# A change to a kernel

A Trainium2 kernel in Tile for eight cores. Each change is traced through the code before it is run; then its result is given, and at the end why.

## The inputs

From the reference program:

~~~python
D_MODEL = 1024
BATCH = 1
SEQ = 1024
DEPTH = 1
N_META = 16
CHUNK = 64
PAD_FRONT = CHUNK - N_META
N_BRANCH = 3
BRANCH_WIDTH = D_MODEL
NORM_EPS = 1e-6
DT_MIN = 0.001
DT_MAX = 0.1
SSD_HEAD_DIM = 64
SSD_HEADS = BRANCH_WIDTH // SSD_HEAD_DIM
SSD_WIDTH = SSD_HEADS * SSD_HEAD_DIM
SSD_GROUPS = 2
SSD_STATE = 128
SSD_CONV = 4
SSD_XBC = SSD_WIDTH + 2 * SSD_GROUPS * SSD_STATE
SC_WIDTH = BRANCH_WIDTH
SC_CONV = 3
DN_HEAD_DIM = 128
DN_HEADS = BRANCH_WIDTH // DN_HEAD_DIM
DN_WIDTH = DN_HEADS * DN_HEAD_DIM
DN_CONV = 4
IN_SIZES = (
    SSD_WIDTH,
    SSD_XBC,
    SSD_HEADS,
    SC_WIDTH,
    SC_WIDTH,
    SC_WIDTH,
    SC_WIDTH,
    3 * DN_WIDTH,
    DN_WIDTH,
    DN_HEADS,
    DN_HEADS,
    N_BRANCH * D_MODEL,
)
IN_WIDTH = sum(IN_SIZES)
kernel_name = "hybrid_ssd_shortconv_gdn_block"
_first_inputs = setup_float32
_narrow_inputs = setup_float32
~~~

The reference program's inputs, by name, type and shape, before any split over the cores:

~~~text
x: bfloat16 [1, 1024, 1024]
meta_tokens: bfloat16 [16, 1024]
norm_pre: bfloat16 [1, 1024]
norm_post: bfloat16 [1, 1024]
w_in: bfloat16 [1, 1024, 13856]
ssd_conv_w: bfloat16 [1, 4, 1536]
ssd_conv_b: bfloat16 [1, 1536]
ssd_dt_bias: bfloat16 [1, 16]
ssd_a_log: bfloat16 [1, 16]
ssd_d: bfloat16 [1, 16]
ssd_norm: bfloat16 [1, 1024]
sc_conv_w: bfloat16 [1, 3, 1024]
dn_conv_w: bfloat16 [1, 4, 3072]
dn_dt_bias: bfloat16 [1, 8]
dn_a_log: bfloat16 [1, 8]
dn_norm: bfloat16 [1, 128]
w_branch: bfloat16 [1, 3, 1024, 1024]
w_out: bfloat16 [1, 1024, 1024]
~~~

## The kernel

This version passes the check below. Parts that the changes do not touch are left out, as marked.

~~~python
import ml_dtypes
import numpy as np
from concourse import bass, mybir
F32 = mybir.dt.float32
BF = mybir.dt.bfloat16
ACT = mybir.ActivationFunctionType
OP = mybir.AluOpType
GROUPS = [list(range(8))]
C = 104
NC_ = 5
PT = C * NC_
OWN = PT // 8
HB = 4 * OWN
D = 1024
EPS = 1e-6
NCH = 2 * NC_
LEVELS = [1, 2, 4, 8, 16, 32, 64]
OFF = dict(z=0, x=1024, B=2048, C=2304, dt=2560, scb=2576, scc=3600, sch=4624, scg=5648,
           q=6672, k=7696, v=8720, dnz=9744, b=10768, a=10776, gate=10784)
def input_shard_spec():
    return {}
def _consts():
# ... lines 23 to 25 left out
    lev = []
# ... lines 27 to 29 left out
    lev = np.stack(lev, axis=1).astype(np.float32)
# ... lines 31 to 36 left out
def kernel(tc, ins, outs):
# ... lines 38 to 48 left out
    pid = nc.sync.partition_id()
# ... lines 50 to 53 left out
    with tc.sbuf_pool(name="big", bufs=1) as big, tc.sbuf_pool(name="cst", bufs=1) as cst, \
            tc.sbuf_pool(name="wk", bufs=2) as wk, \
            tc.psum_pool(name="psA", bufs=2) as psA, tc.psum_pool(name="psG", bufs=4) as psG:
        def ctile(shape, dt, name):
            return cst.tile(shape, dt, name=name)
        def pg(shape, dt=F32):
            return psG.tile(shape, dt, name="g", tag="g")
        XG, WB0, WB1, WB2, WO, SM = 16384, 33024, 49408, 65792, 82176, 98560
        def btile(shape, dt, name, off):
            return big.tile(shape, dt, name=name, offset=off)
# ... lines 64 to 68 left out
        ident = ctile([128, 128], BF, "ident")
# ... lines 70 to 83 left out
        slots.update({nm: 2048 * i for i, nm in enumerate(("scc", "sch", "scb", "scg", "g0", "g1", "g2"))})
        def load_w(nm, col, after=None):
            wt[nm] = btile([128, 8, 128], BF, f"w_{nm}", slots[nm])
            if after is not None:
                nc.vector.tensor_copy(wt[nm][:, 0, 0:1], after)
            nc.sync.dma_start(out=wt[nm][:], in_=w_in[0, :, bass.ds(col, 128)].rearrange("(k p) c -> p k c", p=128))
        for nm in ("k", "q"):
# ... lines 91 to 94 left out
        nrow = 0
        for nm, src, col in (("k", "dn_conv_w", pid * 128 + 1024), ("q", "dn_conv_w", pid * 128),
                             ("v", "dn_conv_w", pid * 128 + 2048), ("x", "ssd_conv_w", pid * 128),
                             ("B", "ssd_conv_w", grp * 128 + 1024), ("C", "ssd_conv_w", grp * 128 + 1280),
                             ("s", "sc_conv_w", pid * 128)):
            kk = 3 if nm == "s" else 4
            row[nm] = [nrow, kk]
            nc.sync.dma_start(out=cwr[nrow:nrow + kk, :], in_=ins[src][0, :, bass.ds(col, 128)])
            nrow += kk
            if nm in ("x", "B", "C"):
                nc.sync.dma_start(out=cwr[nrow:nrow + 1, :], in_=ins["ssd_conv_b"][0:1, bass.ds(col, 128)])
                nrow += 1
                row[nm][1] += 1
        onesb = ctile([128, 128], BF, "onesb")
        nc.vector.memset(onesb[:], 1.0)
        onesf = ctile([C, 128], F32, "onesf")
        nc.vector.memset(onesf[:], 1.0)
        ones = ctile([128, HB], BF, "ones")
        nc.vector.memset(ones[:], 1.0)
        mhalf = ctile([128, 2, OWN], F32, "mhalf")
        nc.gpsimd.memset(mhalf[:], -0.5)
        R96 = ctile([96, C], BF, "R96")
        nc.gpsimd.memset(R96[:], 0.0)
        nc.gpsimd.tensor_scalar(mt[:], mt[:], flag[:, 0:1], 1.0, OP.mult, OP.mult)
        nc.vector.tensor_scalar(xa[:], xa[:], flag[:, 1:2], None, OP.mult)
        nc.vector.tensor_tensor(xo[0][0:16, :], mt[:], xa[:], OP.add)
        xg = [btile([128, 8, 8, OWN], BF, f"xg{p}", XG + 8320 * p) for p in range(2)]
        xs = [ctile([128, 8, OWN], BF, f"xs{p}") for p in range(2)]
        with tc.collective(replica_groups=GROUPS, shared_outs=[xg[0][:], xg[1][:]], sems=2) as cc:
            for p in range(2):
                xn = btile([OWN, D], BF, f"xn{p}", WO + 4096 + 2048 * p)
                ss = wk.tile([OWN, 1], F32, name="ssx", tag="ssx")
                nc.scalar.activation(xn[:], xo[p][:], ACT.Square, accum_out=ss[:])
                nc.vector.tensor_scalar(ss[:], ss[:], 1.0 / D, EPS, OP.mult, OP.add)
                rs = wk.tile([OWN, 1], F32, name="rsx", tag="rsx")
                nc.gpsimd.tensor_tensor(rs[:], ss[:], mhalf[0:OWN, 0, 0:1], OP.pow)
                nc.vector.tensor_scalar(xn[:], xo[p][:], rs[:], None, OP.mult)
                pt = pg([128, 8, OWN + 1], BF)
                for k in range(8):
                    nc.tensor.transpose(pt[:, k, 0:OWN], xn[:, 128 * k:128 * k + 128], ident[0:OWN, 0:OWN])
                nc.vector.tensor_tensor(xs[p][:], pt[:, :, 0:OWN],
                                        gpre[:].unsqueeze(2).to_broadcast([128, 8, OWN]), OP.mult)
                cc.remote_dma_broadcast_einops(xg[p][:].rearrange("p r k t -> p r (k t)"),
                                               xs[p][:].rearrange("p k t -> p (k t)"),
                                               remote_sem=cc.sems[p], repeat="R p c -> S p R c")
                cc.wait_inc(cc.sems[p], 16, acquire=[xg[p][:]])
        pw = psA.tile([128, 512], F32, name="pa", tag="pa")
        for i in range(16):
            nc.tensor.matmul(pw[:], lhsT=onesb[:], rhs=xs[0][:].rearrange("p k t -> p (k t)")[:, 0:512],
                             start=True, stop=True)
        load_w("v", pid * 128 + OFF["v"], xs[1][:, 0, 0:1])
        wsm = ctile([128, 8, 128], BF, "wsm")
        nc.gpsimd.memset(wsm[:], 0.0)
        for c0, col, n in ((0, pid * 2 + OFF["dt"], 2), (2, pid + OFF["a"], 1), (3, pid + OFF["b"], 1)):
            nc.sync.dma_start(out=wsm[:, :, c0:c0 + n],
                              in_=w_in[0, :, bass.ds(col, n)].rearrange("(k p) c -> p k c", p=128))
        identf = ctile([128, 128], F32, "identf")
        m2 = ctile([C, 2, C], BF, "m2")
        lev = ctile([C, len(LEVELS), C], BF, "lev")
        sel = ctile([96, 30], BF, "sel")
        tri = ctile([C, C], F32, "tri")
        load_w("x", pid * 128 + OFF["x"])
        bias3 = ctile([128, 3], BF, "bias3")
        alog3 = ctile([128, 3], BF, "alog3")
        for t, sname, dname in ((bias3, "ssd_dt_bias", "dn_dt_bias"), (alog3, "ssd_a_log", "dn_a_log")):
            nc.sync.dma_start(out=t[:, 0:2], in_=ins[sname][0:1, bass.ds(pid * 2, 2)].to_broadcast([128, 2]))
            nc.sync.dma_start(out=t[:, 2:3], in_=ins[dname][0:1, bass.ds(pid, 1)].to_broadcast([128, 1]))
        nc.sync.dma_start(out=identf[:], in_=t_identf[:, :])
        nc.sync.dma_start(out=tri[:], in_=t_tri[:, :])
# ... lines 164 to 176 left out
        for nm in ("dnz", "z"):
            load_w(nm, pid * 128 + OFF[nm])
        npost = ctile([128, D], BF, "npost")
        nc.sync.dma_start(out=npost[:], in_=ins["norm_post"][0:1, :].to_broadcast([128, D]))
        nc.gpsimd.tensor_scalar(npost[:], npost[:], 0.5, 1.0, OP.mult, OP.mult)
        wb = [None] * 3
        def load_big(nm, src, off):
            t = btile([128, 8, D], BF, nm, off)
            for hf in range(4):
                nc.sync.dma_start(out=t[:, 2 * hf:2 * hf + 2, :],
                                  in_=src[256 * hf:256 * hf + 256, :].rearrange("(k p) c -> p k c", p=128))
            return t
        def load_wb(n, off):
            wb[n] = load_big(f"wb{n}", ins["w_branch"][0, n], off)
        load_wb(1, WB1)
        load_wb(0, WB0)
        load_wb(2, WB2)
        wo = load_big("wo", ins["w_out"][0], WO)
        pcw = pg([128, 32], BF)
        nc.tensor.transpose(pcw[:], cwr[:], ident[0:32, 0:32])
        cwf = ctile([128, 32], F32, "cwf")
        nc.vector.tensor_scalar(cwf[:], pcw[:], 0.5, None, OP.mult)
        dg = {}
        for nm, (r0, kk) in row.items():
            t = ctile([128, kk, 128], BF, f"dg_{nm}")
            for k in range(kk):
                nc.vector.tensor_scalar(t[:, k, :], ident[:], cwf[:, r0 + k:r0 + k + 1], None, OP.mult)
            dg[nm] = t
        def pa():
            return psA.tile([128, HB], F32, name="pa", tag="pa")
        def proj(nm, p):
            ps = [pa(), pa()]
            w = wsm if nm == "sm" else wt[nm]
            for k in range(8):
                for h in range(2):
                    nc.tensor.matmul(ps[h][:], lhsT=w[:, k, :], rhs=xg[p][:, 4 * h:4 * h + 4, k, :],
                                     start=k == 0, stop=k == 7)
            return ps
        hist = {}
        halo = {}
        def newhist(nm):
            hl = 2 if nm == "s" else 3
            t = wk.tile([128, 3 + HB], BF, name="hist", tag="hist", bufs=6)
            if nm not in halo:
                halo[nm] = ctile([128, 3], BF, f"halo_{nm}")
                nc.vector.memset(halo[nm][:], 0.0)
            nc.gpsimd.tensor_copy(t[:, 0:hl], halo[nm][:, 0:hl])
            hist[nm] = t
            return t[:, hl:hl + HB]
        def sethalo(nm):
            hl = 2 if nm == "s" else 3
            nc.gpsimd.tensor_copy(halo[nm][:, 0:hl], hist[nm][:, HB:HB + hl])
        kq = ctile([128, 2, 2 * PT], BF, "kq")
        post = {"k": kq[:, 0, :], "q": kq[:, 1, :]}
        for nm in ("v", "x", "B", "C"):
            post[nm] = ctile([128, 2 * PT], BF, f"p_{nm}")[:]
        def conv(nm, hs):
            hl = 2 if nm == "s" else 3
            ps = [pa(), pa()]
            kk = row[nm][1]
            for k in range(kk):
                for h in range(2):
                    nc.tensor.matmul(ps[h][:], lhsT=dg[nm][:, k, :], rhs=hs[h][:, k:k + HB] if k <= hl else ones[:],
                                     start=k == 0, stop=k == kk - 1)
            return ps
        def silu(o, ps, scale):
            th = wk.tile([128, HB], BF, name="th", tag="th", bufs=3)
            nc.scalar.activation(th[:], ps[:], ACT.Tanh, scale=scale)
            nc.vector.scalar_tensor_tensor(o, th[:], 1.0, ps[:], OP.add, OP.mult)
        def convproj(nm, p):
            ps = proj(nm, p)
            hs = []
            for h in range(2):
                nc.scalar.activation(newhist(nm), ps[h][:], ACT.Copy)
                sethalo(nm)
                hs.append(hist[nm])
            def second():
                pc = conv(nm, hs)
                for h in range(2):
                    t0 = p * PT + h * HB
                    silu(post[nm][:, t0:t0 + HB], pc[h], 1.0)
            return second
        zz = {}
        def zproj(nm, p):
            ps = proj(nm, p)
            zz[nm] = wk.tile([128, PT], BF, name=f"zz_{nm}", tag=f"zz_{nm}", bufs=1)
            for h in range(2):
                silu(zz[nm][:, h * HB:h * HB + HB], ps[h], 0.5)
        yb = {nm: [ctile([128, PT], BF, f"y_{nm}{p}") for p in range(2)] for nm in ("ssd", "dn")}
        gs = [None, None]
        def newgs(p):
            gs[p] = wk.tile([128, 8, 4, OWN], BF, name="gs", tag="gs", bufs=1)
        def gates(n, p):
            ps = proj(f"g{n}", p)
            for h in range(2):
                nc.scalar.activation(gs[p][:, 4 * h:4 * h + 4, n, :], ps[h][:].rearrange("p (r t) -> p r t", t=OWN),
                                     ACT.Tanh, scale=0.5)
        def scproj(p):
            csb, bsb, hs = [], [], []
            def scc():
                ps = proj("scc", p)
                for h in range(2):
                    t = wk.tile([128, HB], BF, name="csb", tag="csb")
                    nc.scalar.activation(t[:], ps[h][:], ACT.Copy)
                    csb.append(t)
            def sch():
                ps = proj("sch", p)
                for h in range(2):
                    nc.vector.tensor_tensor(newhist("s"), ps[h][:], csb[h][:], OP.mult)
                    sethalo("s")
                    hs.append(hist["s"])
            def scb():
                ps = proj("scb", p)
                for h in range(2):
                    t = wk.tile([128, HB], BF, name="bsb", tag="bsb")
                    nc.scalar.activation(t[:], ps[h][:], ACT.Copy)
                    bsb.append(t)
            def scs():
                pc = conv("s", hs)
                for h in range(2):
                    nc.vector.tensor_tensor(csb[h][:], pc[h][:], bsb[h][:], OP.mult)
            def scg():
                ps = proj("scg", p)
                for h in range(2):
                    silu(bsb[h][:], ps[h], 0.5)
                    nc.gpsimd.tensor_tensor(gs[p][:, 4 * h:4 * h + 4, 3, :],
                                            csb[h][:].rearrange("p (r t) -> p r t", t=OWN),
                                            bsb[h][:].rearrange("p (r t) -> p r t", t=OWN), OP.mult)
            return [scc, sch, scb, scs, scg]
        rkk = [ctile([C, NC_, 2], F32, f"rkk{p}") for p in range(2)]
        nrm = [ctile([C, NC_, 2], F32, f"nrm{p}") for p in range(2)]
        s2 = [ctile([C, NC_, 2], F32, f"s2{p}") for p in range(2)]
        br = [ctile([C, NC_], F32, f"br{p}") for p in range(2)]
        br2 = [ctile([C, NC_], F32, f"br2{p}") for p in range(2)]
        ek = [ctile([C, NC_], F32, f"ek{p}") for p in range(2)]
        ec = [ctile([C, NC_], F32, f"ec{p}") for p in range(2)]
        dt2 = [ctile([C, NC_, 2], F32, f"dt2{p}") for p in range(2)]
        def prep(p):
            tl = slice(p * PT, (p + 1) * PT)
            cs = slice(p * NC_, (p + 1) * NC_)
            sq = btile([128, 2, PT], BF, f"sq{p}", SM + 4160)
            nc.gpsimd.tensor_tensor(sq[:], kq[:, :, tl], kq[:, :, tl], OP.mult)
            ps = pg([C, NC_, 2])
            for c in range(NC_):
                t0 = c * C
                for i in range(2):
                    nc.tensor.matmul(ps[:, c, i:i + 1], lhsT=sq[:, i, t0:t0 + C], rhs=onesb[:, 0:1],
                                     start=True, stop=True, skip_group_check=True)
            nc.vector.tensor_scalar(s2[p][:], ps[:], EPS, None, OP.add)
            s2f = s2[p][:].rearrange("p c i -> p (c i)")
            nc.gpsimd.tensor_tensor(rkk[p][:].rearrange("p c i -> p (c i)"), s2f, mhalf[0:C, 0, 0:10], OP.pow)
            nc.vector.tensor_tensor(nrm[p][:], s2[p][:], rkk[p][:], OP.mult)
            rk = rkk[p][:, :, 0]
            nc.gpsimd.tensor_tensor(br[p][:], beta[:, cs], rk, OP.mult)
            nc.gpsimd.tensor_tensor(br2[p][:], br[p][:], rk, OP.mult)
            nc.gpsimd.tensor_tensor(ek[p][:], erem[:, cs, 2], rk, OP.mult)
            nc.vector.tensor_scalar(ec[p][:], s2[p][:, :, 1], 128.0 * EPS, None, OP.mult)
            nc.gpsimd.tensor_copy(dt2[p][:], sp[:, cs, 0:2])
        S = {}
        st = {}
        def chunk_prep(p, c):
            g = p * NC_ + c
            t0 = g * C
            tl = slice(t0, t0 + C)
            d = st[g] = {}
            pt = pg([C, 4, 128], BF)
            for i, nm in enumerate(("k", "v", "x", "B")):
                nc.tensor.transpose(pt[:, i, :], post[nm][:, tl], ident[:])
            R2 = wk.tile([C, 256], BF, name="R2", tag="R2", bufs=5)
            kd = wk.tile([C, 128], BF, name="kd", tag="kd", bufs=5)
            xc = wk.tile([C, 2, 64], BF, name="xc", tag="xc", bufs=5)
            xd = wk.tile([C, 2, 64], BF, name="xd", tag="xd", bufs=5)
            bt = wk.tile([C, 128], BF, name="bt", tag="bt", bufs=5)
            nc.vector.tensor_scalar(R2[:, 0:128], pt[:, 1, :], nrm[p][:, c, 0:1], None, OP.mult)
            nc.scalar.activation(R2[:, 128:256], pt[:, 0, :], ACT.Copy, scale=necg[:, g:g + 1])
            nc.scalar.activation(kd[:], pt[:, 0, :], ACT.Copy, scale=ek[p][:, c:c + 1])
            nc.vector.tensor_tensor(xc[:], pt[:, 2, :].rearrange("p (h e) -> p h e", h=2),
                                    dt2[p][:, c, :].unsqueeze(2).to_broadcast([C, 2, 64]), OP.mult)
            nc.scalar.activation(bt[:], pt[:, 3, :], ACT.Copy)
            nc.gpsimd.tensor_tensor(xd[:], xc[:], erem[:, g, 0:2].unsqueeze(2).to_broadcast([C, 2, 64]), OP.mult)
            pb = pg([128, 3, C])
            for i in range(3):
                nc.tensor.matmul(pb[:, i, :], lhsT=sel[:, 3 * g + i:3 * g + i + 1].to_broadcast([96, 128]), rhs=R96[:], start=i == 0, stop=False,
                                 skip_group_check=True)
            ea = wk.tile([128, 3, C], BF, name="ea", tag="ea", bufs=2)
            nc.scalar.activation(ea[:], pb[:], ACT.Exp)
            nc.tensor.matmul(pb[0:C], lhsT=ident[0:C, 0:C], rhs=m2[:, 1, :].unsqueeze(1).to_broadcast([C, 3, C]),
                             start=False, stop=True, skip_group_check=True)
            dec = wk.tile([C, 3, C], BF, name="dec", tag="dec", bufs=2)
            for i in range(3):
                nc.scalar.activation(dec[:, i, :], pb[0:C, i, :], ACT.Exp, bias=ncum[:, g, i:i + 1])
            qe = wk.tile([128, C], BF, name="qe", tag="qe", bufs=5)
            nc.gpsimd.tensor_tensor(qe[:], post["q"][:, tl], ea[:, 2, :], OP.mult)
            ce = wk.tile([128, 2, C], BF, name="ce", tag="ce", bufs=5)
            nc.gpsimd.tensor_tensor(ce[:], post["C"][:, tl].unsqueeze(1).to_broadcast([128, 2, C]), ea[:, 0:2, :], OP.mult)
            dm = wk.tile([C, C], BF, name="dm", tag="dm", bufs=2)
            nc.gpsimd.tensor_tensor(dm[:], dec[:, 2, :], m2[:, 0, :], OP.mult)
            pk = pg([C, 3, C])
            nc.tensor.matmul(pk[:, 0:2, :], lhsT=post["k"][:, tl], rhs=kq[:, :, tl], start=True, stop=True)
            nc.tensor.matmul(pk[:, 2, :], lhsT=post["B"][:, tl], rhs=post["C"][:, tl], start=True, stop=True)
            LT = wk.tile([C, C], BF, name="LT", tag="LT", bufs=5)
            QK = wk.tile([C, C], BF, name="QK", tag="QK", bufs=5)
            nc.vector.scalar_tensor_tensor(LT[:], pk[:, 0, :], br2[p][:, c:c + 1], dm[:], OP.mult, OP.mult)
            nc.vector.scalar_tensor_tensor(QK[:], pk[:, 1, :], rkk[p][:, c, 0:1], dec[:, 2, :], OP.mult, OP.mult)
            ml = wk.tile([C, 2, C], BF, name="ml", tag="ml", bufs=5)
            nc.vector.tensor_tensor(ml[:], dec[:, 0:2, :], pk[:, 2, :].unsqueeze(1).to_broadcast([C, 2, C]), OP.mult)
            d.update(R2=R2, kd=kd, xc=xc, xd=xd, bt=bt, qe=qe, ce=ce, LT=LT, QK=QK, ml=ml)
        def inverse(gs):
            n = len(gs)
            X = XT = None
            for i, b in enumerate(LEVELS):
                lastl = i == len(LEVELS) - 1
                pT = pg([C, n, C])
                for j, g in enumerate(gs):
                    nc.tensor.matmul(pT[:, j, :], lhsT=st[g]["LT"][:], rhs=ident[0:C, 0:C] if X is None else X[:, j, :],
                                     start=j == 0, stop=False, skip_group_check=True)
                    nc.tensor.matmul(pT[:, j, :], lhsT=ident[0:C, 0:C], rhs=ident[0:C, 0:C],
                                     start=False, stop=True, skip_group_check=True)
                T = wk.tile([C, n, C], BF, name="T", tag="T", bufs=3)
                nc.vector.tensor_tensor(T[:], pT[:], lev[:, i, :].unsqueeze(1).to_broadcast([C, n, C]), OP.mult)
                pXT = pg([C, n, C])
                for j, g in enumerate(gs):
                    nc.tensor.matmul(pXT[:, j, :], lhsT=T[:, j, :], rhs=ident[0:C, 0:C] if X is None else XT[:, j, :],
                                     start=True, stop=True, skip_group_check=True)
                if X is None:
                    Xn = T
                elif not lastl:
                    pX = pg([C, n, C])
                    for j, g in enumerate(gs):
                        nc.tensor.matmul(pX[:, j, :], lhsT=XT[:, j, :], rhs=T[:, j, :],
                                         start=True, stop=True, skip_group_check=True)
                    Xn = wk.tile([C, n, C], BF, name="X", tag="X", bufs=3)
                    nc.vector.tensor_copy(Xn[:], pX[:])
                XTn = wk.tile([C, n, C], BF, name="XT", tag="XT", bufs=4)
                nc.scalar.activation(XTn[:], pXT[:], ACT.Copy)
                X, XT = Xn, XTn
            for j, g in enumerate(gs):
                st[g]["XT"] = XT[:, j, :]
        def chunk_gdn(p, c):
            g = p * NC_ + c
            t0 = g * C
            d = st[g]
            pu = pg([C, 256])
            nc.tensor.matmul(pu[:], lhsT=d["XT"], rhs=d["R2"][:], start=True, stop=True)
            uw = wk.tile([C, 256], BF, name="uw", tag="uw", bufs=4)
            nc.vector.tensor_scalar(uw[:], pu[:], br[p][:, c:c + 1], None, OP.mult)
            pgp = pg([128, 256])
            nc.tensor.matmul(pgp[:, 0:128], lhsT=uw[:, 128:256], rhs=d["kd"][:], start=True, stop=True)
            nc.tensor.matmul(pgp[:, 128:128 + C], lhsT=uw[:, 128:256], rhs=d["QK"][:], start=True, stop=True)
            GT = wk.tile([128, 128], BF, name="GT", tag="GT", bufs=4)
            nc.scalar.activation(GT[:], pgp[:, 0:128], ACT.Copy)
            PTt = wk.tile([128, C], BF, name="PTt", tag="PTt", bufs=4)
            nc.vector.tensor_tensor(PTt[:], pgp[:, 128:128 + C], d["qe"][:], OP.add)
            first = "b" not in S
            ps = pg([128, 128])
            nc.tensor.matmul(ps[:], lhsT=d["kd"][:], rhs=uw[:, 0:128], start=True, stop=first)
            Sb_old = S.get("b")
            if not first:
                nc.tensor.matmul(ps[:], lhsT=GT[:], rhs=Sb_old[:], start=False, stop=True)
            Sb = wk.tile([128, 128], BF, name="Sb", tag="Sb", bufs=3)
            Sf = wk.tile([128, 128], F32, name="Sf", tag="Sf", bufs=3)
            if first:
                nc.vector.tensor_copy(Sb[:], ps[:])
                nc.vector.tensor_copy(Sf[:], ps[:])
            else:
                nc.vector.scalar_tensor_tensor(Sb[:], S["f"][:], etot[:, g, 2:3], ps[:], OP.mult, OP.add)
                nc.vector.scalar_tensor_tensor(Sf[:], S["f"][:], etot[:, g, 2:3], ps[:], OP.mult, OP.add)
            S["b"], S["f"] = Sb, Sf
            po = pg([C, 128])
            nc.tensor.matmul(po[:], lhsT=d["QK"][:], rhs=uw[:, 0:128], start=True, stop=first)
            if not first:
                nc.tensor.matmul(po[:], lhsT=PTt[:], rhs=Sb_old[:], start=False, stop=True)
            junk = wk.tile([C, 128], BF, name="junko", tag="junko")
            ss = wk.tile([C, 1], F32, name="sso", tag="sso", bufs=4)
            nc.scalar.activation(junk[:], po[:], ACT.Square, accum_out=ss[:])
            nc.gpsimd.tensor_scalar(ss[:], ss[:], 1.0 / 128, ec[p][:, c:c + 1], OP.mult, OP.add)
            f = wk.tile([C, 1], F32, name="fo", tag="fo", bufs=4)
            nc.gpsimd.tensor_tensor(f[:], ss[:], mhalf[0:C, 0, 0:1], OP.pow)
            on = wk.tile([C, 128], BF, name="on", tag="on")
            nc.vector.tensor_scalar(on[:], po[:], f[:], None, OP.mult)
            pt = pg([128, C], BF)
            nc.tensor.transpose(pt[:], on[:], ident[0:C, 0:C])
            nc.vector.scalar_tensor_tensor(yb["dn"][p][:, c * C:c * C + C], pt[:], dnh[:], zz["dnz"][:, c * C:c * C + C],
                                           OP.mult, OP.mult)
        def chunk_ssd(p, c):
            g = p * NC_ + c
            t0 = g * C
            d = st[g]
            py = pg([128, C])
            first = "hb" not in S
            for h in range(2):
                hs = slice(64 * h, 64 * h + 64)
                nc.tensor.matmul(py[hs, :], lhsT=d["xc"][:, h, :], rhs=d["ml"][:, h, :], start=True, stop=first,
                                 skip_group_check=True)
                if not first:
                    nc.tensor.matmul(py[hs, :], lhsT=S["hb"][:, hs], rhs=d["ce"][:, h, :], start=False, stop=True,
                                     skip_group_check=True)
            if g < NCH - 1:
                ps = pg([128, 128])
                nc.tensor.matmul(ps[:], lhsT=d["bt"][:], rhs=d["xd"][:].rearrange("p h e -> p (h e)"),
                                 start=True, stop=True)
                hf = wk.tile([128, 128], F32, name="hf", tag="hf", bufs=3)
                hb = wk.tile([128, 128], BF, name="hb", tag="hb", bufs=3)
                if first:
                    nc.vector.tensor_copy(hf[:], ps[:])
                else:
                    for h in range(2):
                        hs = slice(64 * h, 64 * h + 64)
                        nc.vector.scalar_tensor_tensor(hf[:, hs], S["hf"][:, hs], etot[:, g, h:h + 1], ps[:, hs],
                                                       OP.mult, OP.add)
                nc.gpsimd.tensor_copy(hb[:], hf[:])
                S["hb"], S["hf"] = hb, hf
            yv = wk.tile([128, C], BF, name="yv", tag="yv")
            nc.vector.scalar_tensor_tensor(yv[:], post["x"][:, t0:t0 + C], dvf[:], py[:], OP.mult, OP.add)
            nc.vector.tensor_tensor(yb["ssd"][p][:, c * C:c * C + C], yv[:], zz["z"][:, c * C:c * C + C], OP.mult)
        dnh = ctile([128, 1], F32, "dnh")
        nc.gpsimd.tensor_scalar(dnh[:], dnw[:], 0.5, 1.0, OP.mult, OP.mult)
# ... lines 494 to 497 left out
        def a2a(nm, p):
            src = gs[p][:].rearrange("p s n t -> p (s n t)") if nm == "gs" else yb[nm][p][:]
            n = 4 if nm == "gs" else 1
            o = wk.tile([128, 8, n * OWN], BF, name=f"r_{nm}", tag=f"r_{nm}", bufs=2 if nm == "gs" else 1)
            with tc.collective(replica_groups=GROUPS, shared_outs=[o[:]], sems=1) as cc:
                inc = cc.remote_dma_broadcast_einops(o[:], src, remote_sem=cc.sems[0],
                                                     rearrange="R p (S t) -> S p R t")
                cc.wait_inc(cc.sems[0], inc, acquire=[o[:]])
            return o[:].rearrange("p r (n t) -> p r n t", n=n)
        def ssd_norm(r4):
            r = r4[:, :, 0, :]
            q = wk.tile([128, 8, OWN], BF, name="sqs", tag="sqs", bufs=1)
            nc.gpsimd.tensor_tensor(q[:], r, r, OP.mult)
            ps = pg([OWN, 2])
            for j in range(8):
                nc.tensor.matmul(ps[:, j // 4:j // 4 + 1], lhsT=q[:, j, :], rhs=onesb[:, 0:1],
                                 start=j == 0, stop=j % 4 == 3, skip_group_check=True)
            v = wk.tile([OWN, 2], F32, name="rsv", tag="rsv", bufs=1)
            nc.vector.tensor_scalar(v[:], ps[:], 1.0 / 2048, EPS, OP.mult, OP.add)
            rs = wk.tile([OWN, 2], F32, name="rss", tag="rss", bufs=1)
            nc.gpsimd.tensor_tensor(rs[:], v[:], mhalf[0:OWN, 0, 0:2], OP.pow)
            rd = wk.tile([OWN, 2, OWN], F32, name="rd", tag="rd", bufs=1)
            for gI in range(2):
                nc.vector.tensor_scalar(rd[:, gI, :], identf[0:OWN, 0:OWN], rs[:, gI:gI + 1], None, OP.mult)
            pr = pg([128, 2, OWN])
            nc.tensor.matmul(pr[:], lhsT=onesf[0:OWN, :], rhs=rd[:], start=True, stop=True)
            o = wk.tile([128, 8, OWN], BF, name="yns", tag="yns", bufs=1)
            for j in range(8):
                nc.vector.scalar_tensor_tensor(o[:, j, :], r[:, j, :], snh[:, j:j + 1], pr[:, j // 4, :],
                                               OP.mult, OP.mult)
            return o[:]
        def branch(n, p, y, gr, acc):
            if n == 2:
                o = btile([128, 8, OWN], BF, f"mg{p}", SM + 6208)
            else:
                o = acc if acc is not None else btile([128, 8, OWN], F32, f"acc{p}", SM + 4096)
            for mh in range(2):
                ps = pg([128, 4, OWN])
                for m in range(4):
                    mm = 4 * mh + m
                    for r in range(8):
                        nc.tensor.matmul(ps[:, m, :], lhsT=wb[n][:, r, mm * 128:mm * 128 + 128], rhs=y[:, r, :],
                                         start=m == 0 and r == 0, stop=r == 7, skip_group_check=True)
                ms = slice(4 * mh, 4 * mh + 4)
                if acc is None:
                    nc.vector.scalar_tensor_tensor(o[:, ms, :], gr[:, ms, n, :], 1.0, ps[:], OP.add, OP.mult)
                else:
                    tmp = wk.tile([128, 4, OWN], F32, name="btmp", tag="btmp", bufs=1)
                    nc.vector.scalar_tensor_tensor(tmp[:], gr[:, ms, n, :], 1.0, ps[:], OP.add, OP.mult)
                    nc.vector.tensor_tensor(o[:, ms, :], tmp[:], acc[:, ms, :], OP.add)
            return o
        og = [None, None]
        def final(p, merged):
            res = btile([OWN, D], BF, f"res{p}", SM)
            ssf = wk.tile([OWN, 2], F32, name="ssf", tag="ssf")
            pos = []
            for hf in range(2):
                po = psG.tile([OWN, 512], F32, name="g", tag="g")
                for m in range(8):
                    nc.tensor.matmul(po[:], lhsT=merged[:, m, :], rhs=wo[:, m, 512 * hf:512 * hf + 512],
                                     start=m == 0, stop=m == 7)
                junk = btile([OWN, 512], BF, f"junk{p}{hf}", SM + 2048 + 1024 * hf)
                nc.scalar.activation(junk[:], po[:], ACT.Square, accum_out=ssf[:, hf:hf + 1])
                pos.append(po)
            s1 = wk.tile([OWN, 1], F32, name="s1", tag="s1")
            nc.vector.tensor_tensor(s1[:], ssf[:, 0:1], ssf[:, 1:2], OP.add)
            nc.vector.tensor_scalar(s1[:], s1[:], 0.25 / D, EPS, OP.mult, OP.add)
            rs = wk.tile([OWN, 1], F32, name="rsf", tag="rsf")
            nc.gpsimd.tensor_tensor(rs[:], s1[:], mhalf[0:OWN, 0, 0:1], OP.pow)
            for hf in range(2):
                cs = slice(512 * hf, 512 * hf + 512)
                tmp = btile([OWN, 512], F32, f"rtmp{p}{hf}", SM + 2048)
                nc.vector.scalar_tensor_tensor(tmp[:], pos[hf][:], rs[:], npost[0:OWN, cs], OP.mult, OP.mult)
                nc.vector.tensor_tensor(res[:, cs], tmp[:], xo[p][:, cs], OP.add)
            o = btile([OWN, 8, D], BF, f"og{p}", 0)
            with tc.collective(replica_groups=GROUPS, shared_outs=[o[:]], sems=1) as cc:
                inc = cc.remote_dma_broadcast_einops(o[:], res[:], remote_sem=cc.sems[0], repeat="R p c -> S p R c")
                cc.wait_inc(cc.sems[0], inc, acquire=[o[:]])
            if p == 0:
                nc.sync.dma_start(out=out_d[0:OWN - 16, :], in_=o[16:OWN, 0, :])
                nc.sync.dma_start(out=out_d[OWN - 16:PT - 16, :].rearrange("(r t) d -> t r d", t=OWN), in_=o[:, 1:8, :])
            else:
                nc.sync.dma_start(out=out_d[PT - 16:2 * PT - 16, :].rearrange("(r t) d -> t r d", t=OWN), in_=o[:])
        def pipeline(items):
            pending = None
            for it in items:
                nxt = it()
                if pending is not None:
                    pending()
                pending = nxt
            if pending is not None:
                pending()
        def cp(nm, p):
            return lambda: convproj(nm, p)
        def zp(nm, p):
            return lambda: zproj(nm, p)
        raw = ctile([C, NCH, 4], F32, "raw")
        pst = pg([C, NCH, 4])
        def smallproj(p):
            smr = btile([4, PT], F32, f"smr{p}", SM + 2080 * p)
            ps = proj("sm", p)
            for h in range(2):
                nc.vector.tensor_copy(smr[:, h * HB:h * HB + HB], ps[h][0:4, :])
            def second():
                for c in range(NC_):
                    nc.tensor.transpose(pst[:, p * NC_ + c, :], smr[:, c * C:c * C + C], identf[0:4, 0:4])
            return second
        pipeline([cp("k", 0), cp("q", 0), lambda: smallproj(0), lambda: smallproj(1),
                  cp("v", 0), cp("x", 0), cp("B", 0), cp("C", 0), zp("dnz", 0), zp("z", 0)])
        nc.vector.tensor_copy(raw[:], pst[:])
        t1 = ctile([C, NCH, 3], F32, "t1")
        nc.vector.tensor_tensor(t1[:], raw[:, :, 0:3], bias3[0:C, :].unsqueeze(1).to_broadcast([C, NCH, 3]), OP.add)
        ab = ctile([C, NCH, 3], F32, "ab")
        nc.vector.scalar_tensor_tensor(ab[:], t1[:], -1.0, t1[:], OP.mult, OP.max)
# ... lines 612 to 617 left out
        da = ctile([C, NCH, 3], F32, "da")
        nc.vector.scalar_tensor_tensor(da[:], sp[:], -1.0, nea[0:C, :].unsqueeze(1).to_broadcast([C, NCH, 3]),
                                       OP.mult, OP.mult)
        daf = da[:].rearrange("p c i -> p (c i)")
        psc = pg([128, 2, 32])
        nc.tensor.matmul(psc[0:C, 0, 0:30], lhsT=tri[:], rhs=daf, start=True, stop=True)
        nc.tensor.matmul(psc[:, 1, 0:30], lhsT=onesf[:], rhs=daf, start=True, stop=True)
# ... lines 625 to 638 left out
        nc.scalar.activation(necg[:], cum[:, :, 2], ACT.Exp)
        nc.vector.tensor_scalar(necg[:], necg[:], -1.0, None, OP.mult)
        beta = ctile([C, NCH], F32, "beta")
        nc.scalar.activation(beta[:], raw[:, :, 3], ACT.Tanh, scale=0.5)
        nc.vector.tensor_scalar(beta[:], beta[:], 0.5, 0.5, OP.mult, OP.add)
        psr = pg([32, C])
        nc.tensor.transpose(psr[0:30, :], cumf, identf[0:C, 0:C])
        r1 = ctile([30, C], F32, "r1")
# ... lines 647 to 651 left out
        nc.vector.tensor_copy(lo[:], r1[:])
        nc.vector.tensor_tensor(r2[:], r1[:], lo[:], OP.subtract)
        nc.vector.tensor_copy(R96[64:94, :], r2[:])
        def recurrences(p, cs):
            for c in cs:
                chunk_prep(p, c)
            inverse([p * NC_ + c for c in cs])
            for c in cs:
                chunk_gdn(p, c)
                chunk_ssd(p, c)
        rec = {}
        prep(0)
        recurrences(0, (0, 1, 2))
        recurrences(0, (3, 4))
        rec["ssd", 0] = a2a("ssd", 0)
        rec["dn", 0] = a2a("dn", 0)
        pipeline([cp(nm, 1) for nm in ("k", "q", "v", "x", "B", "C")] + [zp("dnz", 1), zp("z", 1)])
        for nm in ("scc", "sch", "scb", "scg"):
            load_w(nm, pid * 128 + OFF[nm])
        for n in range(3):
            load_w(f"g{n}", pid * 128 + OFF["gate"] + n * D)
        prep(1)
        recurrences(1, (0, 1, 2))
        recurrences(1, (3, 4))
        for p in range(2):
            newgs(p)
            pipeline(scproj(p) + [lambda n=n: gates(n, p) for n in range(3)])
            rec["gs", p] = a2a("gs", p)
        for p in range(2):
            if p == 1:
                rec["ssd", 1] = a2a("ssd", 1)
                rec["dn", 1] = a2a("dn", 1)
            gr = rec["gs", p]
            acc = branch(1, p, gr[:, :, 3, :], gr, None)
            acc = branch(0, p, ssd_norm(rec["ssd", p]), gr, acc)
            final(p, branch(2, p, rec["dn", p][:, :, 0, :], gr, acc))
~~~

## The check

Each version is built for the chip and then run in the instruction-level simulator with its race detector on. The run must end, and the outputs must be finite and agree with the reference within bounds. A version can fail by a data race, a semaphore race, a deadlock, NaN or inf, wrong values, a read of memory that it has not written, or a refusal by the build. The simulator fills memory that was never written with NaN and refuses most reads of bytes that still belong to an earlier tile. Tile gives a tile its slot at its first write; tiles of one tag take their slots in the order in which the code first writes them, while other ready work may be reordered; a deadlock over slots is found when the kernel is built.

## Change 1, to the kernel above

~~~diff
--- before.py
+++ after.py
@@ -105,13 +105,12 @@
                 nc.sync.dma_start(out=cwr[nrow:nrow + 1, :], in_=ins["ssd_conv_b"][0:1, bass.ds(col, 128)])
                 nrow += 1
                 row[nm][1] += 1
-        onesb = ctile([128, 128], BF, "onesb")
-        nc.vector.memset(onesb[:], 1.0)
         onesf = ctile([C, 128], F32, "onesf")
         nc.vector.memset(onesf[:], 1.0)
         ones = ctile([128, HB], BF, "ones")
         nc.vector.memset(ones[:], 1.0)
-        mhalf = ctile([128, 2, OWN], F32, "mhalf")
+        onesb = ones[:, 0:128]
+        mhalf = ctile([128, 1, 16], F32, "mhalf")
         nc.gpsimd.memset(mhalf[:], -0.5)
         R96 = ctile([96, C], BF, "R96")
         nc.gpsimd.memset(R96[:], 0.0)
@@ -120,7 +119,13 @@
         nc.vector.tensor_tensor(xo[0][0:16, :], mt[:], xa[:], OP.add)
         xg = [btile([128, 8, 8, OWN], BF, f"xg{p}", XG + 8320 * p) for p in range(2)]
         xs = [ctile([128, 8, OWN], BF, f"xs{p}") for p in range(2)]
-        with tc.collective(replica_groups=GROUPS, shared_outs=[xg[0][:], xg[1][:]], sems=2) as cc:
+        r_in = {(nm, p): ctile([128, 8, n * OWN], BF, f"r_{nm}{p}")
+                for nm, n in (("gs", 4), ("ssd", 1), ("dn", 1)) for p in range(2)}
+        lanes = list(r_in)
+        blk = tc.collective(replica_groups=GROUPS,
+                            shared_outs=[xg[0][:], xg[1][:]] + [t[:] for t in r_in.values()], sems=8)
+        cc = blk.__enter__()
+        if True:
             for p in range(2):
                 xn = btile([OWN, D], BF, f"xn{p}", WO + 4096 + 2048 * p)
                 ss = wk.tile([OWN, 1], F32, name="ssx", tag="ssx")
@@ -140,10 +145,10 @@
                 cc.wait_inc(cc.sems[p], 16, acquire=[xg[p][:]])
         pw = psA.tile([128, 512], F32, name="pa", tag="pa")
         for i in range(16):
-            nc.tensor.matmul(pw[:], lhsT=onesb[:], rhs=xs[0][:].rearrange("p k t -> p (k t)")[:, 0:512],
+            nc.tensor.matmul(pw[:], lhsT=onesb, rhs=xs[0][:].rearrange("p k t -> p (k t)")[:, 0:512],
                              start=True, stop=True)
         load_w("v", pid * 128 + OFF["v"], xs[1][:, 0, 0:1])
-        wsm = ctile([128, 8, 128], BF, "wsm")
+        wsm = btile([128, 8, 128], BF, "wsm", WO + 8192)
         nc.gpsimd.memset(wsm[:], 0.0)
         for c0, col, n in ((0, pid * 2 + OFF["dt"], 2), (2, pid + OFF["a"], 1), (3, pid + OFF["b"], 1)):
             nc.sync.dma_start(out=wsm[:, :, c0:c0 + n],
@@ -191,7 +196,6 @@
         load_wb(1, WB1)
         load_wb(0, WB0)
         load_wb(2, WB2)
-        wo = load_big("wo", ins["w_out"][0], WO)
         pcw = pg([128, 32], BF)
         nc.tensor.transpose(pcw[:], cwr[:], ident[0:32, 0:32])
         cwf = ctile([128, 32], F32, "cwf")
@@ -313,7 +317,6 @@
         dt2 = [ctile([C, NC_, 2], F32, f"dt2{p}") for p in range(2)]
         def prep(p):
             tl = slice(p * PT, (p + 1) * PT)
-            cs = slice(p * NC_, (p + 1) * NC_)
             sq = btile([128, 2, PT], BF, f"sq{p}", SM + 4160)
             nc.gpsimd.tensor_tensor(sq[:], kq[:, :, tl], kq[:, :, tl], OP.mult)
             ps = pg([C, NC_, 2])
@@ -326,6 +329,8 @@
             s2f = s2[p][:].rearrange("p c i -> p (c i)")
             nc.gpsimd.tensor_tensor(rkk[p][:].rearrange("p c i -> p (c i)"), s2f, mhalf[0:C, 0, 0:10], OP.pow)
             nc.vector.tensor_tensor(nrm[p][:], s2[p][:], rkk[p][:], OP.mult)
+        def prep_b(p):
+            cs = slice(p * NC_, (p + 1) * NC_)
             rk = rkk[p][:, :, 0]
             nc.gpsimd.tensor_tensor(br[p][:], beta[:, cs], rk, OP.mult)
             nc.gpsimd.tensor_tensor(br2[p][:], br[p][:], rk, OP.mult)
@@ -381,37 +386,45 @@
             ml = wk.tile([C, 2, C], BF, name="ml", tag="ml", bufs=5)
             nc.vector.tensor_tensor(ml[:], dec[:, 0:2, :], pk[:, 2, :].unsqueeze(1).to_broadcast([C, 2, C]), OP.mult)
             d.update(R2=R2, kd=kd, xc=xc, xd=xd, bt=bt, qe=qe, ce=ce, LT=LT, QK=QK, ml=ml)
-        def inverse(gs):
-            n = len(gs)
-            X = XT = None
+        def inverse(batches):
+            X = [None] * len(batches)
+            XT = [None] * len(batches)
+            idc = ident[0:C, 0:C]
             for i, b in enumerate(LEVELS):
                 lastl = i == len(LEVELS) - 1
-                pT = pg([C, n, C])
-                for j, g in enumerate(gs):
-                    nc.tensor.matmul(pT[:, j, :], lhsT=st[g]["LT"][:], rhs=ident[0:C, 0:C] if X is None else X[:, j, :],
-                                     start=j == 0, stop=False, skip_group_check=True)
-                    nc.tensor.matmul(pT[:, j, :], lhsT=ident[0:C, 0:C], rhs=ident[0:C, 0:C],
-                                     start=False, stop=True, skip_group_check=True)
-                T = wk.tile([C, n, C], BF, name="T", tag="T", bufs=3)
-                nc.vector.tensor_tensor(T[:], pT[:], lev[:, i, :].unsqueeze(1).to_broadcast([C, n, C]), OP.mult)
-                pXT = pg([C, n, C])
-                for j, g in enumerate(gs):
-                    nc.tensor.matmul(pXT[:, j, :], lhsT=T[:, j, :], rhs=ident[0:C, 0:C] if X is None else XT[:, j, :],
-                                     start=True, stop=True, skip_group_check=True)
-                if X is None:
-                    Xn = T
-                elif not lastl:
-                    pX = pg([C, n, C])
-                    for j, g in enumerate(gs):
-                        nc.tensor.matmul(pX[:, j, :], lhsT=XT[:, j, :], rhs=T[:, j, :],
+                T = []
+                for q, gs_ in enumerate(batches):
+                    n = len(gs_)
+                    pT = pg([C, n, C])
+                    nc.tensor.matmul(pT[:], lhsT=idc, rhs=idc.unsqueeze(1).to_broadcast([C, n, C]), start=True,
+                                     stop=False, skip_group_check=True)
+                    for j, g in enumerate(gs_):
+                        nc.tensor.matmul(pT[:, j, :], lhsT=st[g]["LT"][:], rhs=idc if X[q] is None else X[q][:, j, :],
+                                         start=False, stop=True, skip_group_check=True)
+                    t = wk.tile([C, n, C], BF, name="T", tag="T", bufs=3)
+                    nc.vector.tensor_tensor(t[:], pT[:], lev[:, i, :].unsqueeze(1).to_broadcast([C, n, C]), OP.mult)
+                    T.append(t)
+                for q, gs_ in enumerate(batches):
+                    n = len(gs_)
+                    pXT = pg([C, n, C])
+                    for j, g in enumerate(gs_):
+                        nc.tensor.matmul(pXT[:, j, :], lhsT=T[q][:, j, :], rhs=idc if X[q] is None else XT[q][:, j, :],
                                          start=True, stop=True, skip_group_check=True)
-                    Xn = wk.tile([C, n, C], BF, name="X", tag="X", bufs=3)
-                    nc.vector.tensor_copy(Xn[:], pX[:])
-                XTn = wk.tile([C, n, C], BF, name="XT", tag="XT", bufs=4)
-                nc.scalar.activation(XTn[:], pXT[:], ACT.Copy)
-                X, XT = Xn, XTn
-            for j, g in enumerate(gs):
-                st[g]["XT"] = XT[:, j, :]
+                    Xn = T[q]
+                    if X[q] is not None and not lastl:
+                        pX = pg([C, n, C])
+                        for j, g in enumerate(gs_):
+                            nc.tensor.matmul(pX[:, j, :], lhsT=XT[q][:, j, :], rhs=T[q][:, j, :],
+                                             start=True, stop=True, skip_group_check=True)
+                        Xn = wk.tile([C, n, C], BF, name="X", tag="X", bufs=4)
+                        nc.vector.tensor_copy(Xn[:], pX[:])
+                    XTn = wk.tile([C, n, C], BF, name="XT", tag="XT", bufs=4)
+                    nc.scalar.activation(XTn[:], pXT[:], ACT.Copy)
+                    X[q], XT[q] = Xn, XTn
+                yield
+            for q, gs_ in enumerate(batches):
+                for j, g in enumerate(gs_):
+                    st[g]["XT"] = XT[q][:, j, :]
         def chunk_gdn(p, c):
             g = p * NC_ + c
             t0 = g * C
@@ -498,11 +511,9 @@
         def a2a(nm, p):
             src = gs[p][:].rearrange("p s n t -> p (s n t)") if nm == "gs" else yb[nm][p][:]
             n = 4 if nm == "gs" else 1
-            o = wk.tile([128, 8, n * OWN], BF, name=f"r_{nm}", tag=f"r_{nm}", bufs=2 if nm == "gs" else 1)
-            with tc.collective(replica_groups=GROUPS, shared_outs=[o[:]], sems=1) as cc:
-                inc = cc.remote_dma_broadcast_einops(o[:], src, remote_sem=cc.sems[0],
-                                                     rearrange="R p (S t) -> S p R t")
-                cc.wait_inc(cc.sems[0], inc, acquire=[o[:]])
+            o, sem = r_in[nm, p], cc.sems[2 + lanes.index((nm, p))]
+            inc = cc.remote_dma_broadcast_einops(o[:], src, remote_sem=sem, rearrange="R p (S t) -> S p R t")
+            cc.wait_inc(sem, inc, acquire=[o[:]])
             return o[:].rearrange("p r (n t) -> p r n t", n=n)
         def ssd_norm(r4):
             r = r4[:, :, 0, :]
@@ -546,7 +557,6 @@
                     nc.vector.scalar_tensor_tensor(tmp[:], gr[:, ms, n, :], 1.0, ps[:], OP.add, OP.mult)
                     nc.vector.tensor_tensor(o[:, ms, :], tmp[:], acc[:, ms, :], OP.add)
             return o
-        og = [None, None]
         def final(p, merged):
             res = btile([OWN, D], BF, f"res{p}", SM)
             ssf = wk.tile([OWN, 2], F32, name="ssf", tag="ssf")
@@ -569,24 +579,28 @@
                 tmp = btile([OWN, 512], F32, f"rtmp{p}{hf}", SM + 2048)
                 nc.vector.scalar_tensor_tensor(tmp[:], pos[hf][:], rs[:], npost[0:OWN, cs], OP.mult, OP.mult)
                 nc.vector.tensor_tensor(res[:, cs], tmp[:], xo[p][:, cs], OP.add)
-            o = btile([OWN, 8, D], BF, f"og{p}", 0)
-            with tc.collective(replica_groups=GROUPS, shared_outs=[o[:]], sems=1) as cc:
-                inc = cc.remote_dma_broadcast_einops(o[:], res[:], remote_sem=cc.sems[0], repeat="R p c -> S p R c")
-                cc.wait_inc(cc.sems[0], inc, acquire=[o[:]])
+            return res
+        def send_out(co, p, res, o):
+            inc = co.remote_dma_broadcast_einops(o[:], res[:], remote_sem=co.sems[p], repeat="R p c -> S p R c")
+            co.wait_inc(co.sems[p], inc, acquire=[o[:]])
             if p == 0:
                 nc.sync.dma_start(out=out_d[0:OWN - 16, :], in_=o[16:OWN, 0, :])
                 nc.sync.dma_start(out=out_d[OWN - 16:PT - 16, :].rearrange("(r t) d -> t r d", t=OWN), in_=o[:, 1:8, :])
             else:
                 nc.sync.dma_start(out=out_d[PT - 16:2 * PT - 16, :].rearrange("(r t) d -> t r d", t=OWN), in_=o[:])
-        def pipeline(items):
-            pending = None
-            for it in items:
-                nxt = it()
-                if pending is not None:
-                    pending()
-                pending = nxt
-            if pending is not None:
-                pending()
+        class Filler:
+            def __init__(self):
+                self.items, self.pending = [], None
+            def step(self, n=1):
+                for _ in range(n):
+                    nxt = self.items.pop(0)() if self.items else None
+                    if self.pending is not None:
+                        self.pending()
+                    self.pending = nxt
+            def flush(self):
+                while self.items or self.pending is not None:
+                    self.step()
+        fill = Filler()
         def cp(nm, p):
             return lambda: convproj(nm, p)
         def zp(nm, p):
@@ -602,8 +616,9 @@
                 for c in range(NC_):
                     nc.tensor.transpose(pst[:, p * NC_ + c, :], smr[:, c * C:c * C + C], identf[0:4, 0:4])
             return second
-        pipeline([cp("k", 0), cp("q", 0), lambda: smallproj(0), lambda: smallproj(1),
-                  cp("v", 0), cp("x", 0), cp("B", 0), cp("C", 0), zp("dnz", 0), zp("z", 0)])
+        fill.items += [cp("k", 0), cp("q", 0), lambda: smallproj(0), lambda: prep(0), lambda: smallproj(1),
+                       cp("v", 0), cp("x", 0), cp("B", 0), cp("C", 0), zp("dnz", 0), zp("z", 0)]
+        fill.step(6)
         nc.vector.tensor_copy(raw[:], pst[:])
         t1 = ctile([C, NCH, 3], F32, "t1")
         nc.vector.tensor_tensor(t1[:], raw[:, :, 0:3], bias3[0:C, :].unsqueeze(1).to_broadcast([C, NCH, 3]), OP.add)
@@ -652,36 +667,63 @@
         nc.vector.tensor_copy(lo[:], r1[:])
         nc.vector.tensor_tensor(r2[:], r1[:], lo[:], OP.subtract)
         nc.vector.tensor_copy(R96[64:94, :], r2[:])
-        def recurrences(p, cs):
-            for c in cs:
+        def recurrence(p):
+            for c in range(NC_):
                 chunk_prep(p, c)
-            inverse([p * NC_ + c for c in cs])
-            for c in cs:
+                yield
+            yield from inverse([[p * NC_ + c for c in (0, 1, 2)], [p * NC_ + c for c in (3, 4)]])
+            for c in range(NC_):
                 chunk_gdn(p, c)
                 chunk_ssd(p, c)
+                yield
+        def reload(names):
+            for nm in names:
+                load_w(nm, pid * 128 + (OFF["gate"] + int(nm[1]) * D if nm[0] == "g" else OFF[nm]))
+        def run(gen, rate):
+            due = 0.0
+            for _ in gen:
+                due += rate
+                while due >= 1.0:
+                    fill.step()
+                    due -= 1.0
         rec = {}
-        prep(0)
-        recurrences(0, (0, 1, 2))
-        recurrences(0, (3, 4))
+        fill.step(4)
+        prep_b(0)
+        fill.items += [cp("k", 1), cp("q", 1), cp("v", 1), lambda: prep(1), cp("x", 1), cp("B", 1), cp("C", 1),
+                       lambda: prep_b(1), lambda: reload(("scc", "sch", "scb", "scg", "g0", "g1")), lambda: newgs(0)] + scproj(0)
+        wo = load_big("wo", ins["w_out"][0], WO)
+        run(recurrence(0), 0.7)
+        fill.flush()
         rec["ssd", 0] = a2a("ssd", 0)
         rec["dn", 0] = a2a("dn", 0)
-        pipeline([cp(nm, 1) for nm in ("k", "q", "v", "x", "B", "C")] + [zp("dnz", 1), zp("z", 1)])
-        for nm in ("scc", "sch", "scb", "scg"):
-            load_w(nm, pid * 128 + OFF[nm])
-        for n in range(3):
-            load_w(f"g{n}", pid * 128 + OFF["gate"] + n * D)
-        prep(1)
-        recurrences(1, (0, 1, 2))
-        recurrences(1, (3, 4))
-        for p in range(2):
-            newgs(p)
-            pipeline(scproj(p) + [lambda n=n: gates(n, p) for n in range(3)])
+        def send_gs(p):
             rec["gs", p] = a2a("gs", p)
+        mg = [None, None]
+        ysn = [None, None]
+        def norm_ssd(p):
+            ysn[p] = ssd_norm(rec["ssd", p])
+        def mix(n, p):
+            gr = rec["gs", p]
+            y = ysn[p] if n == 0 else gr[:, :, 3, :] if n == 1 else rec["dn", p][:, :, 0, :]
+            mg[p] = branch(n, p, y, gr, mg[p])
+        fill.items += [zp("dnz", 1), zp("z", 1), lambda: reload(("g2",))]
         for p in range(2):
             if p == 1:
-                rec["ssd", 1] = a2a("ssd", 1)
-                rec["dn", 1] = a2a("dn", 1)
-            gr = rec["gs", p]
-            acc = branch(1, p, gr[:, :, 3, :], gr, None)
-            acc = branch(0, p, ssd_norm(rec["ssd", p]), gr, acc)
-            final(p, branch(2, p, rec["dn", p][:, :, 0, :], gr, acc))
+                fill.items += [lambda: newgs(1)] + scproj(1)
+            fill.items += [lambda n=n, p=p: gates(n, p) for n in range(3)] + [lambda p=p: send_gs(p)]
+        fill.items += [lambda: norm_ssd(0), lambda: mix(1, 0), lambda: mix(0, 0), lambda: mix(2, 0)]
+        run(recurrence(1), 1.2)
+        fill.flush()
+        rec["ssd", 1] = a2a("ssd", 1)
+        rec["dn", 1] = a2a("dn", 1)
+        blk.__exit__(None, None, None)
+        og = [btile([OWN, 8, D], BF, f"og{p}", 16384 * p) for p in range(2)]
+        with tc.collective(replica_groups=GROUPS, shared_outs=[og[0][:], og[1][:]], sems=2) as co:
+            res0 = final(0, mg[0])
+            send_out(co, 0, res0, og[0])
+            mix(1, 1)
+            norm_ssd(1)
+            mix(0, 1)
+            mix(2, 1)
+            res1 = final(1, mg[1])
+            send_out(co, 1, res1, og[1])
~~~

### Trace

1. Hunks, in order.
 - `onesb` becomes `ones[:, 0:128]`; `mhalf` shrinks to [128,1,16].
 - Six `r_in` tiles join one collective `blk` with 8 semaphores, opened early.
 - `wsm` moves to `WO + 8192` in `big`; the `wo` load moves later.
 - `prep` is split into `prep` and `prep_b`.
 - `inverse` becomes a generator over two batches; tag `X` gets 4 buffers.
 - `a2a` uses `r_in` and `cc.sems[2..7]`.
 - `final` returns `res`; `send_out` sends under a collective `co`.
 - `pipeline` becomes `Filler`; the main sequence interleaves it with `recurrence`.
 - `og` tiles sit at 0 and 16384.

2. Constants. `ones` is [128,260] of 1.0, so `onesb` is 128 columns of ones. Its printed uses are `lhsT=onesb` and `onesb[:, 0:1]`, both valid on a slice. The printed uses of `mhalf` reach index 0 in the middle dimension and at most `0:10` of 16. Both are filled by memset before use.

3. Space, in bytes per partition with 32-byte padding. Removed: `onesb` 256, `mhalf` 544 to 64 (480), `wsm` 2048 from `cst`; total 2784. Added: the two `gs` receive tiles replace two of 4160; ssd and dn go from one buffer to two, 2 x 1056 = 2112; `X` gains one buffer of 3*104*2 = 624, padded to 640; total 2752. The net is 32 bytes less. `wsm` ends at WO+10240, inside `wo`, so `big` does not grow.

4. Does `wsm` collide in `big`? `xn1` occupies WO+6144 to WO+8192, so `wsm` starts exactly after it. Its last readers are the matmuls of `smallproj(1)`, issued in `fill.step(6)`. `wo = load_big(...)` comes after that, so its overlapping write can wait on finished readers. Tiles in lines 64 to 83 are unseen.

5. Filler, first trips. Step 1 runs k; step 2 runs q and then k's conv; step 3 runs smallproj(0) and q's conv; step 4 runs `prep(0)`, whose reads of `kq` follow both convs, then the transposes of smallproj(0). Step 5 runs smallproj(1); step 6 runs v and then the second transposes. So `raw` copies a complete `pst`. `fill.step(4)` runs x, B, C, dnz; C's conv is flushed in the dnz step. All of `post` for half 0 precedes `prep_b(0)`, which itself follows the writers of `beta` and the others.

6. Recurrence 0 at rate 0.7. There are 5 + 7 + 5 = 17 yields. The first filler step falls at yield 2 (due 1.4) and is z of half 0. `chunk_ssd` reads `zz["z"]` only after yield 12, so it is written. Then k1, q1, v1, prep(1): q1's conv is emitted in the v1 step, so `prep(1)` sees both. `prep_b(1)` follows C1. `fill.flush()` finishes the rest. `hist` with 6 buffers holds at most four live tiles (two convs in flight).

7. Weight reload. `reload` for scc to g1 takes bytes 0 to 12288 after C1's projection; g2 at 12288 is emitted after the dnz and z projections of half 1. Is dnz or z below 12288? The slot table is left out, so this cannot be read directly; the separate late g2 reload is consistent with six conv weights in the first six slots.

8. Chunk buffers. Five `chunk_prep` calls now precede any consumer. `R2`, `kd`, `xc`, `xd`, `bt`, `qe`, `ce`, `LT`, `QK` and `ml` all have `bufs=5`, which suffices exactly. `ea`, `dec` and `dm` have 2 and die within their chunk. Recurrence 1's first chunk reuses slots whose readers were all emitted in recurrence 0.

9. `inverse` slots. T has 3 buffers. Level 0 makes T0, T1, which are also X[0], X[1]. Level 1, batch 0: pT reads X[0]=T0, then T2 takes slot 2. Batch 1: pT reads T1, then T3 takes T0's slot; T0's last reader was batch 0's pT, already emitted. Level 2: T4 takes T1's slot, last read in level 1; T5 takes T2's, last read by level 1's pXT and pX. No cycle. X with 4: level 3's first tile takes level 1's first, last read by level 2's pT. XT with 4: level 2 takes level 0's, last read at level 1. The last-level XT pair survives until `chunk_gdn`: the next recurrence's level 0 takes the other two slots.

10. `inverse` values. One identity matmul with `start=True` writes all n*104 columns (312 at most, 1248 bytes, one bank). The `start=False` matmuls then add LT.T@X per column block. The Trainium skill's PSUM page says the first flag clears the bank's bits and a later matmul without it adds where the bit is set, so each block is I + LT.T@X as before. `X[q]` is replaced only at the end of its own batch's trip, so the level-0 branch holds for batch 1. At the last level `Xn = T[q]` is unused. `st[g]["XT"]` is set after the seventh yield, before `chunk_gdn`.

11. Semaphores. `lanes` is gs0, gs1, ssd0, ssd1, dn0, dn1, giving indices 2 to 7; xg uses 0 and 1. Each is incremented in one exchange and waited for once, so no wait can be met by another exchange. Within `co`, `co.sems[p]` likewise serves one exchange. The `r_in` receive tiles are private per exchange, so an early peer overwrites nothing in them.

12. Recurrence 1 at rate 1.2. dnz1 comes at yield 1, z1 at 2, long before the gdn steps; the single `zz` buffers were last read in recurrence 0. Gates 0 then `send_gs(0)`, then `newgs(1)`. Does `newgs(1)` overwrite `gs` while the send reads it? `gs` has `bufs=1`, so the new tile's first write needs the old tile's release, which depends on all accessors, the send among them. What completion the builder uses for a send in an open block is not printed. The same holds for `res1` over `res0` at SM inside `co`. If that release came only at block exit, a slot cycle would follow; no printed line says so.

13. Mix and output. `mg[p]` goes None, acc, acc, merged through n = 1, 0, 2. acc0 spans SM+4096 to 6176, mg0 SM+6208 to 7248; `sq1` (to 6240) is dead by then. acc1 is written after `mix(2,0)` read acc0; mg1 after `final(0)` read mg0. `yns` with one buffer is consumed by `mix(0,0)` before `norm_ssd(1)`. `res` and `rtmp` end at SM+4096, below acc1.

14. `og` placement. og0 covers 0 to 16384 (weight slots), og1 16384 to 32768 (inside `xg`, which ends at 33024). All projections are emitted before `fill.flush()` returns and `blk` exits before `og` is created, so `xg` can be released. The closures bind `p` by default argument or literal, so no late binding occurs.

15. Weighing. No printed line gives a certain fault. The riskiest access is the rewriting of a sent source in an open block (`newgs(1)`, `res1`); the tile release over all accessors orders it. If something fails, a slot cycle there (D) comes first, then a race on the source. The forecast is a pass.

Verdict before the run: it passes the check (chance of passing: 75 in 100).

### Result

The version passed the check.

## Why change 1 passed

A near version read memory that it had not written, or went out of bounds:

~~~text
concourse.bass_interp.WorkerFailure: Worker process crashed during simulation: 1 (exit code 1), 2 (exit code 1), 3 (exit code 1), 4 (exit code 1), 5 (exit code 1), 6 (exit code 1), 7 (exit code 1), 8 (exit code 1)
Worker 1 raised RuntimeError: Attempt to read data for sbuf tensor p_C_330 (id: 70) accessed memory that's uninitialized
(The other workers' errors are in this exception's `raised`, and on stderr.)
~~~

From that version to this one:

~~~diff
--- before.py
+++ after.py
@@ -677,9 +677,7 @@
                 chunk_ssd(p, c)
                 yield
-        def reload():
-            for nm in ("scc", "sch", "scb", "scg"):
-                load_w(nm, pid * 128 + OFF[nm])
-            for n in range(3):
-                load_w(f"g{n}", pid * 128 + OFF["gate"] + n * D)
+        def reload(names):
+            for nm in names:
+                load_w(nm, pid * 128 + (OFF["gate"] + int(nm[1]) * D if nm[0] == "g" else OFF[nm]))
         def run(gen, rate):
             due = 0.0
@@ -690,8 +688,8 @@
                     due -= 1.0
         rec = {}
-        fill.step(3)
+        fill.step(4)
         prep_b(0)
         fill.items += [cp("k", 1), cp("q", 1), cp("v", 1), lambda: prep(1), cp("x", 1), cp("B", 1), cp("C", 1),
-                       lambda: prep_b(1), zp("dnz", 1), zp("z", 1), reload]
+                       lambda: prep_b(1), lambda: reload(("scc", "sch", "scb", "scg", "g0", "g1")), lambda: newgs(0)] + scproj(0)
         wo = load_big("wo", ins["w_out"][0], WO)
         run(recurrence(0), 0.7)
@@ -709,7 +707,9 @@
             y = ysn[p] if n == 0 else gr[:, :, 3, :] if n == 1 else rec["dn", p][:, :, 0, :]
             mg[p] = branch(n, p, y, gr, mg[p])
+        fill.items += [zp("dnz", 1), zp("z", 1), lambda: reload(("g2",))]
         for p in range(2):
-            fill.items += [lambda p=p: newgs(p)] + scproj(p) + [lambda n=n, p=p: gates(n, p) for n in range(3)]
-            fill.items += [lambda p=p: send_gs(p)]
+            if p == 1:
+                fill.items += [lambda: newgs(1)] + scproj(1)
+            fill.items += [lambda n=n, p=p: gates(n, p) for n in range(3)] + [lambda p=p: send_gs(p)]
         fill.items += [lambda: norm_ssd(0), lambda: mix(1, 0), lambda: mix(0, 0), lambda: mix(2, 0)]
         run(recurrence(1), 1.2)
~~~

`Filler.step` calls a new item first and only afterwards the closure left by the one before. A `convproj` convolution is therefore emitted one step after its projection. In code order the reader must come after that later step.

After `fill.step(6)`, v's closure is pending. `fill.step(4)` takes x, B, C and dnz, and the dnz trip emits C's convolution, which writes `post["C"]` for half 0. Only then does `run(recurrence(0), 0.7)` enter `chunk_prep`, which reads `post["C"][:, tl]` in `ce` and in the `pk` matmul.

The near version had `fill.step(3)`: x, B, C, with C's closure still pending. At rate 0.7 the first filler step comes at yield 2, after two chunks have been prepared, so `p_C` was read before any write. The message names `p_C`; B's closure had already run in the C trip. The rule, from the code and the message: a dependency exists only on a write already emitted, and most reads of never-written bytes are refused, as that of `p_C` was here.

The same hunk takes `zp("dnz", 1)` out of recurrence 0's list. With `fill.step(3)` it would have been the eleventh filler step, at yield 16, replacing `zz["dnz"]` before `chunk_gdn(0, 4)`: likely wrong values.

On a chip. No chip run of this version is shown, and a pass in the simulator leaves that open.

The trace in hindsight. The forecast was right. Step 5 decided it: "C's conv is flushed in the dnz step" is exactly what the near version lacked, and step 6 placed the first filler step at yield 2. Recounted: 2784 bytes removed against 2752 added, 17 yields, `T` slots 0, 1, 2, 0, 1, 2, receive semaphores 2 to 7, `acc0` ending at SM+6176, all correct. Step 4 (lines 64 to 83) and step 7 (the first entries of `slots`) rested on left-out lines, and step 12 on unprinted builder behaviour. The result settles step 12's doubt: no slot cycle or reported race arose from rewriting the sent `gs` and `res` while their collective was open.

To carry over. When a software pipeline emits each item's second half one step late, count the steps before every reader and confirm that the writer's second half, not just its first, has been emitted.
